# A change to a kernel

A Trainium2 kernel in Tile. Each change is traced through the code before it is run; then its result is given, and at the end why.

## The inputs

From the reference program:

~~~python
D_MODEL = 1024
BATCH = 1
SEQ = 1024
DEPTH = 1
N_MEM = 256
RET_HEADS = 4
RET_DV = D_MODEL // 2 // RET_HEADS
RET_DK = RET_DV // 2
RET_QK_W = RET_HEADS * RET_DK
RET_V_W = RET_HEADS * RET_DV
DIFF_HEADS = 4
DIFF_DH = D_MODEL // 2 // DIFF_HEADS // 2
DIFF_DV = 2 * DIFF_DH
DIFF_QK_W = DIFF_HEADS * 2 * DIFF_DH
DIFF_V_W = DIFF_HEADS * DIFF_DV
MIX_W = RET_V_W + DIFF_V_W
IN_COLS = 2 * RET_QK_W + 2 * RET_V_W + 2 * DIFF_QK_W + DIFF_V_W
XATTN_HEADS = 4
XATTN_DH = D_MODEL // XATTN_HEADS
D_FF = ((8 * D_MODEL // 3 + 127) // 128) * 128
RET_CHUNK = 128
Q_BLOCK = 128
ROPE_BASE = 10000.0
EPS = 1e-6
CHUNK = 64
N_MIXERS = 2
N_POOL_LAYERS = (DEPTH + N_MIXERS - 1) // N_MIXERS
N_GLA_LAYERS = DEPTH // N_MIXERS
POOL_WIDTH = D_MODEL
POOL_WINDOWS = (2, 4, 8, 16)
POOL_GROUPS = len(POOL_WINDOWS)
POOL_GROUP_DIM = POOL_WIDTH // POOL_GROUPS
GLA_HEADS = 4
GLA_KEY_WIDTH = D_MODEL // 2
GLA_VALUE_WIDTH = D_MODEL
GLA_HEAD_K = GLA_KEY_WIDTH // GLA_HEADS
def setup_inputs(seed=0):
    out = dict(first_inputs(seed))
    for name, value in second_inputs(seed + 1).items():
        if name != "x":
            out[name + "_2"] = value
    return out
def setup_inputs(seed=0):
    import zlib
    import numpy as np
    out = dict(_drawn_inputs(seed))
    spreads = {}
    factors = {'ffn1_norm': 4.518,
     'ret_out_norm': 7.858,
     'diff_lq1': 7.277,
     'diff_lk1': 8.0,
     'diff_out_norm': 5.625,
     'xattn_norm': 8.0,
     'mem_norm': 8.0,
     'ffn2_norm': 7.998,
     'norm_w_2': 4.281,
     'pool_group_b_2': 5.313,
     'final_norm_w_2': 7.99,
     'diff_lq2': 8.0,
     'diff_lk2': 8.0}
    for name, (base, spread) in spreads.items():
        noise = np.random.default_rng([zlib.crc32(name.encode()), seed]).standard_normal(out[name].shape)
        drawn = base * np.exp(spread * noise) if base else spread * noise
        out[name] = __import__('jax').numpy.asarray(drawn.astype(out[name].dtype))
    for name, factor in factors.items():
        out[name] = (out[name] * factor).astype(out[name].dtype)
    return out
~~~

## The kernel

This version passes the check below.

~~~python
import math
from contextlib import ExitStack
import numpy as np
import concourse.bass as bass
import concourse.tile as tile
from concourse import mybir
from concourse._compat import with_exitstack
F32 = mybir.dt.float32
F32R = mybir.dt.float32r
I32 = mybir.dt.int32
AF = mybir.ActivationFunctionType
ALU = mybir.AluOpType
AX = mybir.AxisListType.X
P = 128
D = 1024
S = 1024
NK = D // P
MEM0 = 4
X0 = 0
NPRE = 2
XA = 5
H2 = 512
NF = 22
NM = 256
EPS = 1e-6
GAINS = ["ffn1_norm", "mix_norm", "xattn_norm", "mem_norm", "ffn2_norm", "final_norm",
         "norm_w_2", "pool_group_b_2", "pool_scale_2", "final_norm_w_2"]
@with_exitstack
def block_kernel(ctx: ExitStack, tc: tile.TileContext, a: dict, out: bass.AP):
    nc = tc.nc
    V, A, T, G = nc.vector, nc.scalar, nc.tensor, nc.gpsimd
    const = ctx.enter_context(tc.tile_pool(name="const", bufs=1))
    sb = ctx.enter_context(tc.tile_pool(name="sb", bufs=1))
    ps = ctx.enter_context(tc.tile_pool(name="ps", bufs=1, space=bass.MemoryType.PSUM))
    dr = ctx.enter_context(tc.tile_pool(name="dr", bufs=1, space=bass.MemoryType.DRAM))
    cnt = [0]
    def nm(s):
        cnt[0] += 1
        return f"{s}_{cnt[0]}"
    TAGS = {"raw": 2, "A": 4, "B": 4, "g": 5, "acc": 4}
    ROLES = {"raw": "raw", "acc": "acc",
             "m": "A", "u2": "g",
             "g": "g", "hA": "A", "hB": "B",
             "p": "A", "aT": "B", "v": "B", "tab": "B", "tp": "g", "qs": "g", "oh": "acc",
             "xo": "A", "xp": "A", "xq": "B", "kv": "g",
             "pl": "A", "y": "B", "u": "g"}
    def pt(role, shape, dt=F32):
        tag = ROLES.get(role, role)
        return sb.tile([P] + shape, dt, tag=tag, bufs=TAGS[tag], name=nm(role))
    def b4(shape, dt=F32R):
        return sb.tile([P] + shape, dt, tag="b4", bufs=24, name=nm("b4"))
    def nt(shape=[H2], dt=F32):
        return sb.tile([P] + shape, dt, tag="nt", bufs=3, name=nm("nt"))
    def ty(n, dt=F32):
        tag, bufs = ("ty", 24) if n <= 4 else ("tz", 6)
        return sb.tile([P, n], dt, tag=tag, bufs=bufs, name=nm(tag))
    def acc_tile():
        return sb.tile([P, H2], F32, tag="acc", bufs=TAGS["acc"], name=nm("acc"))
    def rs_tile(n=H2):
        return sb.tile([P, n], F32, tag="rs", bufs=2, name=nm("rs"))
    def w4():
        return sb.tile([P, 1024], F32R, tag="w", bufs=10, name=nm("w"))
    def sc2():
        return ps.tile([P, 2, H2], F32, tag="sc", bufs=2, name=nm("sc"))
    def mm1():
        return ps.tile([P, H2], F32, tag="mm", bufs=2, name=nm("mm"))
    def ax1():
        return ps.tile([P, H2], F32, tag="ax", bufs=2, name=nm("ax"))
    def dram(shape, dt=F32):
        n = nm("dr")
        return dr.tile(shape, dt, tag=n, name=n)
    def dma(dst, src):
        dst, src = (t.bitcast(F32) if t.dtype == F32R else t for t in (dst, src))
        nc.sync.dma_start(dst, src)
    def cload(name, shape, pool=const):
        t = pool.tile(shape, F32, tag=name, name=name + "_sb")
        dma(t, a[name])
        return t
    def split(hi, lo, src):
        A.activation(hi, src, AF.Copy)
        V.tensor_tensor(lo, src, hi.bitcast(F32), op=ALU.subtract)
    def load_raw(src, role="raw"):
        r = pt(role, [1024])
        dma(r, src)
        return r
    def load_w(src, r=None):
        if r is None:
            r = load_raw(src)
        hi, lo = w4(), w4()
        split(hi, lo, r)
        return hi, lo
    def wcol(w, c):
        return w[0][:, tsl(c)], w[1][:, tsl(c)]
    PASS = ((0, 0), (0, 1), (1, 0))
    def mm3(o, pairs):
        n = len(pairs)
        for i, (w, x) in enumerate(pairs):
            for j, (p, q) in enumerate(PASS):
                T.matmul(o, w[p], x[q], start=(i == 0 and j == 0), stop=(i == n - 1 and j == 2))
    def rsqrt(v, n):
        i, y, t = ty(n, I32), ty(n), ty(n)
        V.tensor_scalar(i, v.bitcast(I32), 1, None, op0=ALU.arith_shift_right)
        V.tensor_scalar(y.bitcast(I32), i, -1.0, 1597463007.0, op0=ALU.mult, op1=ALU.add)
        for _ in range(3):
            V.scalar_tensor_tensor(t, v, -0.5, y, op0=ALU.mult, op1=ALU.mult)
            V.tensor_tensor(t, t, y, op=ALU.mult)
            V.scalar_tensor_tensor(y, t, 1.5, y, op0=ALU.add, op1=ALU.mult)
        return y
    def sums(acc, n, pin=False):
        o = ax1()
        for j, t in enumerate(acc):
            for i in range(n):
                x = T.matmul(o[:, j * n + i:j * n + i + 1], t[:, tsl(i)], inv, start=True, stop=True)
                if pin:
                    tc.keep_in_program_order(x)
        return o
    def rows(y, n, both=False):
        o = ax1()[:, :n * P]
        for t in range(n):
            tc.keep_in_program_order(T.matmul(o[:, tsl(t)], y[:, t:t + 1].to_broadcast([P, P]), ident, start=True, stop=True))
        r = rs_tile(n * P)
        A.activation(r, o, AF.Copy)
        return (r, o) if both else r
    def weave(a, na, b, nb):
        ia = ib = 0
        while ia < na or ib < nb:
            if ib >= nb or (ia < na and ia * nb <= ib * na):
                next(a, None)
                ia += 1
            else:
                next(b, None)
                ib += 1
        for g in (a, b):
            for _ in g:
                pass
    def sl(h):
        return slice(h * H2, (h + 1) * H2)
    def tsl(t):
        return slice(t * P, (t + 1) * P)
    gains = cload("gains", [P, 80])
    ones = const.tile([P, P], F32, tag="ones", name="ones")
    V.memset(ones, 1.0)
    inv = const.tile([P, 1], F32, tag="inv", name="inv")
    V.memset(inv, 1.0 / D)
    def gcol(name, d):
        c = GAINS.index(name) * 8 + d
        return gains[:, c:c + 1]
    class Norm:
        def __init__(self, gain, first=None):
            self.gain, self.first = gain, first
            self.t = [[None] * NK, [None] * NK]
            self.acc = [[None, None], [None, None]]
            self._rs = [None, None]
            self.rs1 = [None, None]
            self._nat = [None, None]
        def add(self, h, d, x, sq_pool=False):
            t = self.t[h][d] = b4([2, H2])
            g = self.gain(d)
            A.activation(t[:, 0, :], x, AF.Copy, scale=g)
            V.scalar_tensor_tensor(t[:, 1, :], x, g, t[:, 0, :].bitcast(F32), op0=ALU.mult, op1=ALU.subtract)
            q = nt() if d else acc_tile()
            if sq_pool:
                G.tensor_tensor(q, x, x, op=ALU.mult)
            else:
                A.activation(q, x, AF.Square)
            if d == 0:
                self.acc[h][0] = q
            if self.first:
                f = self.first(d)
                if d == 0:
                    acc = self.acc[h][1] = acc_tile()
                    V.tensor_scalar(acc, q, f, None, op0=ALU.mult)
                else:
                    acc = self.acc[h][1]
                    V.scalar_tensor_tensor(acc, q, f, acc, op0=ALU.mult, op1=ALU.add)
            if d:
                G.tensor_tensor(self.acc[h][0], self.acc[h][0], q, op=ALU.add)
        def nat_rs(self, h):
            if self._nat[h] is None:
                o = sums([t for t in self.acc[h] if t is not None], 4)
                n = 8 if self.first else 4
                v = ty(n)
                V.tensor_scalar(v[:, 0:4], o[:, 0:4], EPS, None, op0=ALU.add)
                if self.first:
                    V.scalar_tensor_tensor(v[:, 4:8], v[:, 0:4], EPS, o[:, 4:8], op0=ALU.mult, op1=ALU.add)
                y = rsqrt(v, n)
                z = sb.tile([P, n], F32, tag="rsn", bufs=3, name=nm("rsn"))
                V.tensor_copy(z, y)
                self.rs1[h] = z[:, 0:4]
                self._nat[h] = z[:, n - 4:n]
            return self._nat[h]
        def rs(self, h):
            if self._rs[h] is None:
                self._rs[h] = rows(self.nat_rs(h), 4)
            return self._rs[h]
        def nat(self, tt):
            return self.nat_rs(tt // 4)[:, tt % 4:tt % 4 + 1]
        def x(self, k, h, c=slice(0, H2)):
            t = self.t[h][k]
            return t[:, 0, c], t[:, 1, c]
    def nat_group(src, gi, xs, ntt, evac):
        w = [load_w(src[gi, q]) for q in range(4)]
        for tt in range(ntt):
            o = mm1()
            n = 0
            for k in range(NK):
                x = xs(k, tt)
                for p, q in ((0, 0), (1, 0), (0, 1)):
                    T.matmul(o, x[q], w[k // 2][p][:, (k % 2) * H2:(k % 2 + 1) * H2], start=(n == 0), stop=(n == 23))
                    n += 1
            evac(tt, o)
            yield
    def run(g):
        for _ in g:
            pass
    xT = [[None] * 4 for _ in range(2)]
    def xt(h, d):
        return xT[h][d // 2][:, d % 2, :]
    kT_d = dram([NK, 2, P, NM])
    v_d = dram([2, 2, P, D])
    memT = [b4([4, NM], F32) for _ in range(2)]
    wk_raw, wk0 = {}, (w4(), w4())
    r = pt("raw", [1024])
    mhi, mlo = [pt("m", [4, NM], F32R) for _ in range(2)], [pt("m", [4, NM], F32R) for _ in range(2)]
    for i in range(4):
        if i < 2:
            dma(r[:, sl(i)], a["wk"][0][:, sl(i)])
            split(wk0[0][:, sl(i)], wk0[1][:, sl(i)], r[:, sl(i)])
        dma(memT[i // 2][:, i % 2 * 2:i % 2 * 2 + 2], a["memT"][2 * i:2 * i + 2].rearrange("k p t -> p k t"))
        for k in (2 * i, 2 * i + 1):
            x = memT[k // 4][:, k % 4, :]
            g = gcol("mem_norm", k)
            hi, lo = mhi[k // 4][:, k % 4, :], mlo[k // 4][:, k % 4, :]
            A.activation(hi, x, AF.Copy, scale=g)
            V.scalar_tensor_tensor(lo, x, g, hi.bitcast(F32), op0=ALU.mult, op1=ALU.subtract)
    ident = cload("ident", [P, P])
    for t in range(1, 1 + NPRE):
        wk_raw[t] = load_raw(a["wk"][t], "raw" if t < 2 else "aT")
    def xm(k, c):
        return mhi[k // 4][:, k % 4, c], mlo[k // 4][:, k % 4, c]
    def mem_gen():
        macc = acc_tile()[:, :NM]
        for k in range(NK):
            x = memT[k // 4][:, k % 4, :]
            q = nt([NM]) if k else macc
            G.tensor_tensor(q, x, x, op=ALU.mult)
            if k:
                G.tensor_tensor(macc, macc, q, op=ALU.add)
        def evac(t, o):
            f = pt("u2", [2, NM])
            V.tensor_tensor(f, o.rearrange("p (t m) -> p t m", t=2), mrs.unsqueeze(1).to_broadcast([P, 2, NM]), op=ALU.mult)
            hi, lo = pt("u2", [2, NM], F32R), pt("u2", [2, NM], F32R)
            split(hi, lo, f)
            dma(kT_d[t:t + 2, 0].rearrange("t p m -> p t m"), hi)
            dma(kT_d[t:t + 2, 1].rearrange("t p m -> p t m"), lo)
        prev = None
        for t in range(0, NK, 2):
            o = mm1()
            for i in range(2):
                w = load_w(a["wk"][t + i], wk_raw.get(t + i)) if t + i else wk0
                mm3(o[:, i * NM:(i + 1) * NM], [(wcol(w, k), xm(k, slice(0, NM))) for k in range(NK)])
                if i == 0:
                    if t == 2:
                        o1 = sums([macc], 2, True)
                        mv = ty(2)
                        V.tensor_scalar(mv, o1[:, 0:2], EPS, None, op0=ALU.add)
                        mrn = rsqrt(mv, 2)
                    yield
            if t == 2:
                mrs = rows(mrn, 2)
                evac(*prev)
            if t:
                evac(t, o)
            prev = t, o
            yield
        for g in range(4):
            w = [load_w(a["wv"][g, q]) for q in range(2)]
            hi, lo = pt("u2", [2, NM], F32R), pt("u2", [2, NM], F32R)
            for tt in range(2):
                o = mm1()[:, :NM]
                n = 0
                for k in range(NK):
                    x = xm(k, tsl(tt))
                    for p, q in ((0, 0), (1, 0), (0, 1)):
                        T.matmul(o, x[q], w[k // 4][p][:, (k % 4) * NM:(k % 4 + 1) * NM], start=(n == 0), stop=(n == 23))
                        n += 1
                r = mrn[:, tt:tt + 1]
                A.activation(hi[:, tt, :], o, AF.Copy, scale=r)
                V.scalar_tensor_tensor(lo[:, tt, :], o, r, hi[:, tt, :].bitcast(F32), op0=ALU.mult, op1=ALU.subtract)
            for hl, t in ((0, hi), (1, lo)):
                dma(v_d[:, hl, :, g * NM:(g + 1) * NM].rearrange("t p e -> p t e"), t)
            yield
    mem = mem_gen()
    def ffn(nrm, wg, wu, wd, finish, between=()):
        def gu(fs, hmajor, role):
            w = {}
            hid = {f: [] for f in fs}
            for f, h in [(f, h) for h in range(2) for f in fs] if hmajor else [(f, h) for f in fs for h in range(2)]:
                if f not in w:
                    w[f] = load_w(wg[f]), load_w(wu[f])
                o = sc2()
                nrm.nat_rs(h)
                for j in range(2):
                    mm3(o[:, j, :], [(wcol(w[f][j], k), nrm.x(k, h)) for k in range(NK)])
                g, u = pt("g", [H2]), pt("g", [H2])
                r = nrm.rs(h)
                V.tensor_tensor(g, o[:, 0, :], r, op=ALU.mult)
                A.activation(g, g, AF.Silu)
                V.tensor_tensor(u, o[:, 1, :], r, op=ALU.mult)
                V.tensor_tensor(u, u, g, op=ALU.mult)
                t = pt(role, [2, H2], F32R)
                split(t[:, 0, :], t[:, 1, :], u)
                hid[f].append((t[:, 0, :], t[:, 1, :]))
                if hmajor:
                    for fn in between[len(hid[fs[0]]) + len(hid[fs[1]]) - 1:][:1]:
                        fn()
            return [(load_w(wd[f]), hid[f]) for f in fs]
        def down(blk, last):
            for h in range(2):
                for d in range(NK):
                    o = mm1() if d % 2 else ax1()
                    mm3(o, [(wcol(w, d), hid[h]) for w, hid in blk])
                    V.scalar_tensor_tensor(xt(h, d), o, 0.5, xt(h, d), op0=ALU.mult, op1=ALU.add)
                    if last:
                        finish(h, d)
        prev = None
        for b in range(NF // 2):
            now = gu([2 * b, 2 * b + 1], b == 0, "hA" if b % 2 else "hB")
            if prev is not None:
                down(prev, False)
            prev = now
        down(prev, True)
    def finisher(nrm, spill=None):
        def finish(h, d):
            nrm.add(h, d, xt(h, d))
            if spill is not None:
                dma(spill[d][:, sl(h)], xt(h, d))
        return finish
    def load_xT(h, src, js=range(4)):
        for j in js:
            xT[h][j] = b4([2, H2], F32)
            for e in range(2):
                dma(xT[h][j][:, e, :], src[2 * j + e][:, sl(h)])
    n1 = Norm(lambda d: gcol("ffn1_norm", d))
    def x_in(h, js=range(4)):
        load_xT(h, a["xT"], js)
        for j in js:
            for d in (2 * j, 2 * j + 1):
                n1.add(h, d, xt(h, d), h == 1 and d % 2 == 0)
    def mem_next(n):
        for _ in range(n):
            next(mem, None)
    for i in range(MEM0):
        next(mem)
        if 0 <= i - X0 < 4:
            x_in(0, [i - X0])
    nmix = Norm(lambda d: gcol("mix_norm", d))
    xs1 = [dram([P, S]) for _ in range(NK)]
    ffn(n1, a["w1g"], a["w1u"], a["w1d"], finisher(nmix, xs1),
        (lambda: mem_next(3), lambda: (x_in(1), mem_next(1)), lambda: mem_next(1), lambda: mem_next(9)))
    nxa = Norm(lambda d: gcol("xattn_norm", d))
    cmask = cload("cmask", [P, P])
    dgain = const.tile([P, 4], F32, tag="dgain", name="dgain_sb")
    dma(dgain, a["dgain"])
    V.tensor_scalar(dgain, dgain, 0.8, None, op0=ALU.mult)
    lv = pt("qs", [4, 64])
    for i in range(4):
        dma(lv[:, i, :], a["dlam"][i].partition_broadcast(P))
    lam = const.tile([P, 4], F32, tag="lam", name="lam_sb")
    le = ty(2)
    for i in range(2):
        lp = pt("qs", [64])
        V.tensor_tensor(lp, lv[:, 2 * i, :], lv[:, 2 * i + 1, :], op=ALU.mult)
        V.tensor_reduce(le[:, i:i + 1], lp, axis=AX, op=ALU.add)
    le2 = ty(2)
    A.activation(le2, le, AF.Exp)
    V.tensor_tensor(lam[:, 0:1], le2[:, 1:2], le2[:, 0:1], op=ALU.subtract)
    V.tensor_scalar(lam[:, 1:2], lam[:, 0:1], -0.2, None, op0=ALU.add)
    neglam = lam[:, 1:2]
    def xmix(k, tt):
        return nmix.x(k, tt // 4, tsl(tt % 4))
    dv_d = dram([8, P, H2])
    def evac_dv(tt, o):
        f = pt("tp", [H2])
        A.activation(f, o, AF.Copy, scale=nmix.nat(tt))
        dma(dv_d[tt], f)
    yd_d = [dram([2, P, S]) for _ in range(4)]
    dqk_d = [[dram([2, P, S]) for _ in range(2)] for _ in range(4)]
    def diff_proj(hd):
        w = [load_w(a["win_t"][j * 4 + hd]) for j in range(2)]
        for h in range(2):
            for j in range(2):
                o = mm1()
                nmix.nat_rs(h)
                mm3(o, [(wcol(w[j], k), nmix.x(k, h)) for k in range(NK)])
                f = pt("tp", [H2])
                V.scalar_tensor_tensor(f, o, 0.125 if j == 0 else 1.0, nmix.rs(h), op0=ALU.mult, op1=ALU.mult)
                hi, lo = pt("tp", [H2], F32R), pt("tp", [H2], F32R)
                split(hi, lo, f)
                dma(dqk_d[hd][j][0, :, sl(h)], hi)
                dma(dqk_d[hd][j][1, :, sl(h)], lo)
                yield
    def diff_attn(hd):
        qd, kd = dqk_d[hd]
        def load(h):
            q, k1, k2 = b4([2, H2]), b4([2, H2]), b4([2, H2])
            for t, src in ((k1, (kd, 0, kd, 0)), (q, (qd, 0, qd, 1)), (k2, (kd, 1, kd, 1))):
                for i in range(2):
                    dma(t[i * 64:i * 64 + 64], src[2 * i][src[2 * i + 1], :, sl(h)].rearrange("(c p) t -> p c t", c=2))
            return q, k1, k2
        qk = [load(0), load(1)]
        v = pt("v", [8, P])
        dma(v, dv_d[:, :, tsl(hd)].rearrange("t p e -> p t e"))
        oh, ss = [None] * 2, [None] * 2
        def weights(half, il):
            w = (half * 4 + il + 1) * P
            r = ty(2)
            pr, sm = [], []
            for c in range(2):
                o = sc2().rearrange("p b n -> p (b n)")
                for b in range(half + 1):
                    n = max(min(w - b * H2, H2), 256)
                    for ki in (1, 2):
                        T.matmul(o[:, b * H2:b * H2 + n], qk[half][0][:, c, tsl(il)], qk[b][ki][:, c, :n],
                                 start=(ki == 1), stop=(ki == 2))
                V.tensor_tensor(o[:, w - P:w], o[:, w - P:w], cmask, op=ALU.add)
                m, s = ty(1), ty(1)
                V.tensor_reduce(m, o[:, :w], axis=AX, op=ALU.max, negate=True)
                p = pt("p", [S])
                A.activation(p[:, :w], o[:, :w], AF.Exp, bias=m, accum_out=s)
                V.reciprocal(r[:, c:c + 1], s)
                pr.append(p)
                sm.append(s)
            r1 = ty(1)
            V.tensor_scalar(r1, r[:, 1:2], sm[0], neglam, op0=ALU.mult, op1=ALU.mult)
            V.scalar_tensor_tensor(pr[0][:, :w], pr[1][:, :w], r1, pr[0][:, :w], op0=ALU.mult, op1=ALU.add)
            return pr[0], r
        def turn(half, il, p, r):
            i = half * 4 + il
            aT = pt("aT", [S])
            for j0 in range(0, i + 1, 4):
                nj = min(4, i + 1 - j0)
                o = ax1()
                for j in range(nj):
                    T.transpose(o[:, tsl(j)], p[:, tsl(j0 + j)], ident)
                A.activation(aT[:, j0 * P:(j0 + nj) * P], o[:, :nj * P], AF.Copy)
            return aT, r
        def values(half, il, aT, r):
            i = half * 4 + il
            if il == 0:
                oh[half], ss[half] = pt("oh", [4, P]), ty(4)
            oo = ax1()
            for j in range(i + 1):
                T.matmul(oo[:, :P], aT[:, tsl(j)], v[:, j, :], start=(j == 0), stop=(j == i))
            A.activation(oh[half][:, il, :], oo[:, :P], AF.Copy, scale=r[:, 0:1])
            q = pt("qs", [P])
            A.activation(q, oh[half][:, il, :], AF.Square, accum_out=ss[half][:, il:il + 1])
        def close(half, il):
            if il < 3:
                return
            vv = ty(4)
            V.tensor_scalar(vv, ss[half], 1.0 / P, EPS, op0=ALU.mult, op1=ALU.add)
            y = rsqrt(vv, 4)
            for il in range(4):
                t = oh[half][:, il, :]
                V.tensor_scalar(t, t, y[:, il:il + 1], None, op0=ALU.mult)
        def store(half, il):
            if il < 3:
                return
            o = ax1()
            for il in range(4):
                T.transpose(o[:, tsl(il)], oh[half][:, il, :], ident)
            hi, lo = nt([H2], F32R), nt([H2], F32R)
            A.activation(hi, o, AF.Copy, scale=dgain[:, hd:hd + 1])
            V.scalar_tensor_tensor(lo, o, dgain[:, hd:hd + 1], hi.bitcast(F32), op0=ALU.mult, op1=ALU.subtract)
            dma(yd_d[hd][0, :, sl(half)], hi)
            dma(yd_d[hd][1, :, sl(half)], lo)
        return weights, turn, values, close, store
    qk_d, rv_d = dram([8, P, H2]), dram([8, P, H2])
    def evac_qk(tt, o):
        t = pt("tp", [8, 2, 32])
        A.activation(t.rearrange("p h c d -> p (h c d)"), o, AF.Copy, scale=nmix.nat(tt))
        tab = pt("tab", [2, 8, 2, 32])
        dma(tab, a["rot"][tt])
        u = pt("tp", [8, 2, 32])
        for c in range(2):
            V.tensor_tensor(u[:, :, c, :], t[:, :, 1 - c, :], tab[:, 1, :, c, :], op=ALU.mult)
        V.tensor_tensor(t, t, tab[:, 0], op=ALU.mult)
        V.tensor_tensor(u, u, t, op=ALU.add)
        dma(qk_d[tt], u.rearrange("p h c d -> p (h c d)"))
    def evac_rv(tt, o):
        f = pt("tp", [H2])
        A.activation(f, o, AF.Copy, scale=nmix.nat(tt))
        dma(rv_d[tt], f)
    run(diff_proj(0))
    run(nat_group(a["win_n"], 3, xmix, 8, evac_dv))
    def attn_gen():
        units = [(hd, u) for hd in range(4) for u in range(8)]
        heads, x = {}, {}
        for n in range(len(units) + 4):
            for stage in range(5):
                m = n - stage
                if not 0 <= m < len(units):
                    continue
                hd, u = units[m]
                if hd not in heads:
                    heads[hd] = diff_attn(hd)
                half, il = u // 4, u % 4
                fn = heads[hd][stage]
                if stage == 0:
                    x[m] = fn(half, il)
                elif stage < 3:
                    x[m] = fn(half, il, *x[m])
                else:
                    fn(half, il)
            yield
    def proj_gen():
        yield from diff_proj(1)
        yield from diff_proj(2)
        yield from diff_proj(3)
        yield from nat_group(a["win_n"], 0, xmix, 8, evac_qk)
        yield from nat_group(a["win_n"], 1, xmix, 8, evac_rv)
    weave(attn_gen(), 36, proj_gen(), 28)
    rc = b4([2, H2], F32)
    rmask, rgain = rc[:, 0, :], rc[:, 1, :]
    dma(rgain, a["rgain"].partition_broadcast(P))
    dma(rmask, a["rmask"])
    gch = const.tile([P, 2], F32, tag="gch", name="gch_sb")
    dma(gch, a["gch"])
    qd2 = b4([2, 2, 2, P], F32)
    G.memset(qd2, 0.0)
    yr = [None, None]
    gts = [None] * 4
    def evac_rg(tt, o):
        if tt % 2 == 0:
            gts[tt // 2] = pt(("aT", "v", "tab", "aT")[tt // 2], [2, H2])
        f = gts[tt // 2][:, tt % 2, :]
        A.activation(f, o, AF.Silu, scale=nmix.nat(tt))
        V.tensor_tensor(f, f, rgain, op=ALU.mult)
    def ret_gen():
        qkv, kz, inn, os_ = [None] * 8, [None] * 8, [None] * 8, [None] * 8
        ss, R = [None, None], [None]
        def load(tt):
            qkv[tt] = pt("p", [2, H2])
            dma(qkv[tt][:, 0, :], qk_d[tt])
            dma(qkv[tt][:, 1, :], rv_d[tt])
        def turn(tt):
            o = ax1()
            for j in range(4):
                T.transpose(o[:, tsl(j)], qkv[tt][:, 0, tsl(j)], ident)
            qd = qd2[:, tt % 2]
            ov = o.rearrange("p (j n) -> p j n", n=P)
            V.tensor_copy(qd[0:64, :, 0, :], ov[0:64, 0:2, :])
            V.tensor_copy(qd[64:128, :, 1, :], ov[64:128, 0:2, :])
            kz[tt] = pt("tp", [256])
            A.activation(kz[tt], o[:, 256:512], AF.Copy)
        def inner(tt):
            qd = qd2[:, tt % 2]
            o = ax1()
            for j in range(2):
                T.matmul(o[:, j * 256:(j + 1) * 256], kz[tt][:, tsl(j)], qd[:, j].rearrange("p h n -> p (h n)"), start=True, stop=True)
            inn[tt] = pt("tp", [H2])
            V.tensor_tensor(inn[tt], o, rmask, op=ALU.mult)
        def outer(tt):
            half, tl = tt // 4, tt % 4
            qd = qd2[:, tt % 2]
            if tl == 0:
                ss[half] = ty(16)
            oo = sc2()[:, 0, :]
            for h in range(4):
                T.matmul(oo[:, tsl(h)], inn[tt][:, tsl(h)], qkv[tt][:, 1, tsl(h)], start=True, stop=(tt == 0))
                if tt > 0:
                    T.matmul(oo[:, tsl(h)], qd[:, h // 2, h % 2, :], R[0][:, h // 2, :], start=False, stop=True)
            if tt < 7:
                kv = ax1()
                Rn = pt("tp", [2, P])
                for j in range(2):
                    T.matmul(kv[:, j * 256:(j + 1) * 256], qkv[tt][:, 0, 256 + j * P:256 + (j + 1) * P],
                             qkv[tt][:, 1, j * 256:(j + 1) * 256], start=True, stop=True)
                    for c in range(2):
                        cs = slice(c * 64, c * 64 + 64)
                        src = kv[cs, j * 256 + c * P:j * 256 + (c + 1) * P]
                        if tt == 0:
                            V.tensor_copy(Rn[cs, j, :], src)
                        else:
                            V.scalar_tensor_tensor(Rn[cs, j, :], R[0][cs, j, :], gch[cs, j:j + 1], src, op0=ALU.mult, op1=ALU.add)
                R[0] = Rn
            os_[tt] = acc_tile()
            A.activation(os_[tt], oo, AF.Copy)
            for h in range(4):
                q = pt("qs", [P])
                A.activation(q, os_[tt][:, tsl(h)], AF.Square, accum_out=ss[half][:, tl * 4 + h:tl * 4 + h + 1])
        def close(tt):
            half, tl = tt // 4, tt % 4
            if tl < 3:
                return
            yr[half] = [(b4([2, H2]), b4([2, H2])) for _ in range(2)]
            vv = ty(16)
            V.tensor_scalar(vv, ss[half], 1.0 / P, EPS, op0=ALU.mult, op1=ALU.add)
            y = rsqrt(vv, 16)
            for tt in range(tt - 3, tt + 1):
                for h in range(4):
                    c = (tt % 4) * 4 + h
                    V.scalar_tensor_tensor(os_[tt][:, tsl(h)], os_[tt][:, tsl(h)], y[:, c:c + 1], gts[tt // 2][:, tt % 2, tsl(h)],
                                           op0=ALU.mult, op1=ALU.mult)
        def store(tt):
            half = tt // 4
            for tt in range(tt - 3, tt + 1):
                o = ax1()
                for h in range(4):
                    T.transpose(o[:, tsl(h)], os_[tt][:, tsl(h)], ident)
                for j in range(2):
                    hi, lo = yr[half][j]
                    src = o[:, j * 256:(j + 1) * 256].rearrange("p (h n) -> p h n", n=P)
                    A.activation(hi[:, :, tsl(tt % 4)], src, AF.Copy)
                    V.tensor_tensor(lo[:, :, tsl(tt % 4)], src, hi[:, :, tsl(tt % 4)].bitcast(F32), op=ALU.subtract)
        stages = (load, turn, inner, outer, close)
        for n in range(8 + len(stages) - 1):
            for i in reversed(range(len(stages))):
                if 0 <= n - i < 8:
                    stages[i](n - i)
                    if i == 4 and (n - i) % 4 == 3:
                        yield
                        store(n - i)
            yield
    def proj_add(pieces, xs, h, d, o):
        mm3(o, [(wcol(w, d), x) for w, x in zip(pieces, xs)])
        V.tensor_tensor(xt(h, d), o, xt(h, d), op=ALU.add)
    def yd_load(h):
        yd = []
        for hd in range(4):
            t = b4([2, H2])
            for hl in range(2):
                dma(t[:, hl, :], yd_d[hd][hl, :, sl(h)])
            yd.append((t[:, 0, :], t[:, 1, :]))
        load_xT(h, xs1)
        return yd
    def out_gen():
        yield from nat_group(a["win_n"], 2, xmix, 8, evac_rg)
        w = [load_w(a["wout"][4 + j]) for j in range(4)]
        for h in range(2):
            yd = yd_load(h)
            for d in range(NK):
                proj_add(w, yd, h, d, mm1())
                if d % 2:
                    yield
    weave(ret_gen(), 14, out_gen(), 16)
    fin = finisher(nxa)
    wo_r = [load_w(a["wout"][j]) for j in range(4)]
    for h in range(2):
        for d in range(NK):
            proj_add(wo_r, [(yr[h][j // 2][0][:, j % 2, :], yr[h][j // 2][1][:, j % 2, :]) for j in range(4)],
                     h, d, mm1() if d % 2 else ax1())
            fin(h, d)
    nf2 = Norm(lambda d: gcol("ffn2_norm", d))
    fin2 = finisher(nf2)
    wq, wo, kts, vts, xq, xo = {}, {}, {}, {}, {}, {}
    def xa_q(n):
        hd, h = n // 2, n % 2
        if h == 0:
            wq[hd] = [load_w(a["wq"][2 * hd + j]) for j in range(2)]
        xq[n] = []
        for j in range(2):
            t = pt("xq", [2, H2], F32R)
            o = mm1()
            nxa.nat_rs(h)
            mm3(o, [(wcol(wq[hd][j], k), nxa.x(k, h)) for k in range(NK)])
            f = nt()
            V.scalar_tensor_tensor(f, o, 1.0 / 16, nxa.rs(h), op0=ALU.mult, op1=ALU.mult)
            split(t[:, 0, :], t[:, 1, :], f)
            xq[n].append(t)
            yield
    def xa_attn(n):
        hd, h = n // 2, n % 2
        if h == 0:
            kts[hd], vts[hd] = [], []
            for hl in range(2):
                k = pt("kv", [2, NM], F32R)
                dma(k, kT_d[2 * hd:2 * hd + 2, hl].rearrange("j p m -> p j m"))
                v = pt("kv", [2, NM], F32R)
                dma(v, v_d[:, hl, :, hd * NM:(hd + 1) * NM].rearrange("t p e -> p t e"))
                kts[hd].append(k), vts[hd].append(v)
        kt, vt, q = kts[hd], vts[hd], xq[n]
        pT = [pt("xp", [2, H2], F32R) for _ in range(2)]
        def weights(tp):
            o = sc2()
            m, s, r = ty(2), ty(2), ty(2)
            for e in range(2):
                t = tsl(tp * 2 + e)
                i = 0
                for j in range(2):
                    for x, y in PASS:
                        T.matmul(o[:, 0, e * NM:(e + 1) * NM], q[j][:, x, t], kt[y][:, j, :], start=(i == 0), stop=(i == 5))
                        i += 1
            V.tensor_reduce(m, o[:, 0, :].rearrange("p (e m) -> p e m", e=2), axis=AX, op=ALU.max, negate=True)
            p = nt([2, NM])
            for e in range(2):
                A.activation(p[:, e, :], o[:, 0, e * NM:(e + 1) * NM], AF.Exp, bias=m[:, e:e + 1], accum_out=s[:, e:e + 1])
            V.reciprocal(r, s)
            for e in range(2):
                V.tensor_scalar(p[:, e, :], p[:, e, :], r[:, e:e + 1], None, op0=ALU.mult)
            return p
        def turn(tp, p):
            o = ax1()
            for e in range(2):
                for mt in range(2):
                    T.transpose(o[:, mt * 256 + e * P:mt * 256 + (e + 1) * P], p[:, e, tsl(mt)], ident)
            dst = slice(tp * 256, tp * 256 + 256)
            src = o.rearrange("p (m t) -> p m t", m=2)
            A.activation(pT[0][:, :, dst], src, AF.Copy)
            V.tensor_tensor(pT[1][:, :, dst], src, pT[0][:, :, dst].bitcast(F32), op=ALU.subtract)
        p0 = weights(0)
        yield
        p1 = weights(1)
        yield
        turn(0, p0)
        yield
        turn(1, p1)
        yield
        xo[n] = []
        for j in range(2):
            t = pt("xo", [2, H2], F32R)
            o = ax1()
            mm3(o, [((vt[0][:, mt, tsl(j)], vt[1][:, mt, tsl(j)]), (pT[0][:, mt, :], pT[1][:, mt, :])) for mt in range(2)])
            split(t[:, 0, :], t[:, 1, :], o)
            xo[n].append(t)
        yield
    def xa_o(n, last):
        hd, h = n // 2, n % 2
        if h == 0:
            wo[hd] = [load_w(a["wo"][2 * hd + j]) for j in range(2)]
        for d in range(NK):
            proj_add(wo[hd], [(t[:, 0, :], t[:, 1, :]) for t in xo[n]], h, d, mm1() if last and d % 2 else mm1())
            if last:
                fin2(h, d)
            yield
    run(xa_q(0))
    for n in range(8):
        def fill():
            if n < 7:
                yield from xa_q(n + 1)
            if n > 0:
                yield from xa_o(n - 1, n == 7)
        weave(xa_attn(n), XA, fill(), (2 if n < 7 else 0) + (8 if n else 0))
    run(xa_o(7, True))
    gfg = const.tile([P, 8], F32, tag="gfg", name="gfg_sb")
    V.tensor_tensor(gfg, gains[:, 40:48], gains[:, 48:56], op=ALU.mult)
    gf2 = const.tile([P, 8], F32, tag="gf2", name="gf2_sb")
    V.tensor_tensor(gf2, gains[:, 40:48], gains[:, 40:48], op=ALU.mult)
    npl = Norm(lambda d: gfg[:, d:d + 1], lambda d: gf2[:, d:d + 1])
    xs2 = [dram([P, S]) for _ in range(NK)]
    ffn(nf2, a["w2g"], a["w2u"], a["w2d"], finisher(npl, xs2))
    ptab = cload("ptab", [P, 64])
    yp = [[None] * NK, [None] * NK]
    ysp = [dram([P, 2, H2]) for _ in range(4)]
    def pool_weights(g):
        wg = [load_w(a["pin"][8 + 2 * g + j]) for j in range(2)]
        wu = [load_w(a["pin"][2 * g + j]) for j in range(2)]
        r = pt("raw", [1024])
        dma(r[:, :H2], a["gw"][g].rearrange("p k d -> p (k d)"))
        gw = w4()
        split(gw[:, :H2], gw[:, H2:], r[:, :H2])
        return wg, wu, [gw[:, c].rearrange("p (k d) -> p k d", k=2) for c in (sl(0), sl(1))]
    def pool_in(g, h, wg, wu, carry):
        o = sc2()
        npl.nat_rs(h)
        for j in range(2):
            mm3(o[:, j, :], [(wcol(wg[j], k), npl.x(k, h)) for k in range(NK)])
        rs = npl.rs(h)
        sg = [acc_tile(), acc_tile()]
        for j in range(2):
            V.tensor_tensor(sg[j], o[:, j, :], rs, op=ALU.mult)
            A.activation(sg[j], sg[j], AF.Silu)
        pooled = []
        for j in range(2):
            o = mm1()
            mm3(o, [(wcol(wu[j], k), npl.x(k, h)) for k in range(NK)])
            u = pt("u", [16 + H2])
            if h == 0:
                V.memset(u[:, 0:16], 0.0)
            else:
                V.tensor_copy(u[:, 0:16], carry[j])
            V.tensor_tensor(u[:, 16:], o, rs, op=ALU.mult)
            if h == 0:
                carry[j] = ty(16)
                V.tensor_copy(carry[j], u[:, H2:])
            s = u
            for l in range(g + 1):
                st = 1 << l
                s2 = pt("u", [16 + H2])
                lo = 2 * st - 1
                V.tensor_tensor(s2[:, lo:], s[:, lo:], s[:, lo - st:16 + H2 - st], op=ALU.add)
                s = s2
            pf = pt("u", [H2])
            V.scalar_tensor_tensor(pf, s[:, 16:], 1.0 / (2 << g), u[:, 16:], op0=ALU.mult, op1=ALU.subtract)
            if h == 0:
                V.tensor_tensor(pf[:, 0:16], s[:, 16:32], ptab[:, g * 16:(g + 1) * 16], op=ALU.mult)
                V.tensor_tensor(pf[:, 0:16], pf[:, 0:16], u[:, 16:32], op=ALU.subtract)
            t = pt("pl", [2, H2], F32R)
            split(t[:, 0, :], t[:, 1, :], pf)
            pooled.append((t[:, 0, :], t[:, 1, :]))
        return sg, pooled
    def pool_out(g, h, gw, sg, pooled):
        gh, gl = gw
        for j in range(2):
            ct = 2 * g + j
            o = ax1()
            mm3(o, [((gh[:, kt, tsl(j)], gl[:, kt, tsl(j)]), pooled[kt]) for kt in range(2)])
            V.scalar_tensor_tensor(sg[j], o, gcol("pool_group_b_2", ct), sg[j], op0=ALU.add, op1=ALU.mult)
            sc = gcol("pool_scale_2", ct)
            if ct < 4:
                t = b4([2, H2])
            elif h == 0:
                t = pt("y", [2, H2], F32R)
            else:
                t = pt("pl", [2, H2], F32R)
            A.activation(t[:, 0, :], sg[j], AF.Copy, scale=sc)
            V.scalar_tensor_tensor(t[:, 1, :], sg[j], sc, t[:, 0, :].bitcast(F32), op0=ALU.mult, op1=ALU.subtract)
            if h and ct >= 4:
                dma(ysp[ct - 4], t)
            yp[h][ct] = (t[:, 0, :], t[:, 1, :])
    prev = None
    for g in range(4):
        wg, wu, gw = pool_weights(g)
        carry = [None, None]
        for h in range(2):
            now = (g, h, gw) + pool_in(g, h, wg, wu, carry)
            if prev is not None:
                pool_out(*prev)
            prev = now
    r1, ysq, fw = {}, {}, {}
    def out_init(h):
        load_xT(h, xs2)
        if h:
            for ct in range(4, 8):
                t = b4([2, H2])
                dma(t, ysp[ct - 4])
                yp[1][ct] = (t[:, 0, :], t[:, 1, :])
    def out_proj(h, c0, n, d):
        c = slice(c0, c0 + n)
        if d not in fw:
            fw[d] = load_w(a["pout"][d])
        z = xt(h, d)[:, c]
        o = (mm1() if d % 2 else ax1())[:, :n]
        mm3(o, [(wcol(fw[d], k), (yp[h][k][0][:, c], yp[h][k][1][:, c])) for k in range(NK)])
        if h not in r1:
            r1[h] = rows(npl.rs1[h], 4)
        V.scalar_tensor_tensor(z, z, gcol("final_norm", d), r1[h][:, c], op0=ALU.mult, op1=ALU.mult)
        if c0 + n == H2:
            del fw[d]
        V.tensor_tensor(z, o, z, op=ALU.add)
        q = (nt() if d else acc_tile())[:, :n]
        A.activation(q, z, AF.Square)
        if d in (0, 6, 7):
            ysq[h, c0, d] = q
        else:
            G.tensor_tensor(ysq[h, c0, 0], ysq[h, c0, 0], q, op=ALU.add)
        if d >= 5:
            A.activation(z, z, AF.Copy, scale=gcol("final_norm_w_2", d))
    def out_norm(h, c0, n):
        m = n // P
        o = ax1()
        for i in range(m):
            for d in (0, 6, 7):
                T.matmul(o[:, i:i + 1], ysq[h, c0, d][:, tsl(i)], inv, start=(d == 0), stop=(d == 7))
        v = ty(m)
        V.tensor_scalar(v, o[:, :m], EPS, None, op0=ALU.add)
        return rsqrt(v, m)
    def out_store(h, c0, n, y):
        y = rows(y, n // P, True)
        c = slice(c0, c0 + n)
        for j in (0, 3, 1, 2):
            for d in (2 * j, 2 * j + 1):
                z = xt(h, d)[:, c]
                if d >= 5:
                    G.tensor_tensor(z, z, y[0], op=ALU.mult)
                else:
                    V.scalar_tensor_tensor(z, z, gcol("final_norm_w_2", d), y[1], op0=ALU.mult, op1=ALU.mult)
            cc = slice(h * H2 + c0, h * H2 + c0 + n)
            (nc.sync if j < 2 or not c0 else A).dma_start(out[2 * j:2 * j + 2, :, cc].rearrange("d p s -> p d s"), xT[h][j][:, :, c])
    Q2 = H2 // 2
    out_init(0)
    out_proj(0, 0, H2, 0)
    pool_out(*prev)
    for d in range(1, NK):
        out_proj(0, 0, H2, d)
    out_init(1)
    for d in range(NK + 3):
        if d < NK:
            out_proj(1, 0, Q2, d)
        if d == 1:
            y = out_norm(0, 0, H2)
        if d == 2:
            out_store(0, 0, H2, y)
        if d == NK:
            y = out_norm(1, 0, Q2)
        if d >= 3:
            out_proj(1, Q2, Q2, d - 3)
        if d == NK:
            out_store(1, 0, Q2, y)
    out_store(1, Q2, Q2, out_norm(1, Q2, Q2))
def _tables():
    f = np.float32
    lg = np.log(1.0 - 2.0 ** (-5.0 - np.arange(4, dtype=np.float64)))
    n = np.arange(P)
    inv = 1.0 / (10000.0 ** (np.arange(0, 64, 2, dtype=f) / f(64)))
    ang = (np.arange(S, dtype=f)[:, None] * inv[None, :].astype(f)).astype(f)
    cos, sin = np.cos(ang.astype(np.float64)), np.sin(ang.astype(np.float64))
    rot = np.zeros((8, P, 2, 8, 2, 32))
    for h in range(4):
        qs = np.exp((n + 1.0) * lg[h])
        ks = 0.125 * np.exp((P - 1.0 - n) * lg[h])
        for b, sc in ((0, qs), (1, ks)):
            for t in range(8):
                c, s = cos[t * P:(t + 1) * P], sin[t * P:(t + 1) * P]
                for z in range(2):
                    rot[t, :, 0, b * 4 + h, z] = c * sc[:, None]
                    rot[t, :, 1, b * 4 + h, z] = (s if z else -s) * sc[:, None]
    rmask = np.zeros((P, 4, P))
    gch = np.zeros((P, 2))
    for h in range(4):
        rmask[:, h] = np.where(n[:, None] <= n[None, :], np.exp(-P * lg[h]), 0.0)
        gch[(h % 2) * 64:(h % 2) * 64 + 64, h // 2] = np.exp(P * lg[h])
    cmask = np.where(n[:, None] >= n[None, :], 0.0, -1e30)
    ptab = np.zeros((P, 4, 16))
    for g in range(4):
        ptab[:, g] = 1.0 / np.minimum(np.arange(1, 17), 2 << g)
    return {"rot": rot.reshape(8, P, 2, 8, 2, 32).astype(f), "rmask": rmask.reshape(P, H2).astype(f),
            "gch": gch.astype(f), "cmask": cmask.astype(f), "ptab": ptab.reshape(P, 64).astype(f),
            "ident": np.eye(P, dtype=f)}
def _layout(i):
    c = np.ascontiguousarray
    def cols(w):
        k, n = w.shape
        return c(w.reshape(NK, P, n // P, P).transpose(2, 1, 0, 3)).reshape(n // P, P, 1024)
    def groups(w):
        k, n = w.shape
        return c(w.reshape(4, 2, P, n // H2, H2).transpose(3, 0, 2, 1, 4)).reshape(n // H2, 4, P, 1024)
    def rows(w):
        return c(w.reshape(-1, P, 1024))
    i = {k: np.asarray(v) for k, v in i.items()}
    r = dict(_tables())
    r["gains"] = c(np.concatenate([i[n].reshape(NK, P) for n in GAINS]).T)
    r["memT"] = c(i["mem"][0].T).reshape(NK, P, NM)
    r["xT"] = c(i["x"][0].T).reshape(NK, P, S)
    wkv = i["xattn_wkv"][0]
    r["wk"] = cols(wkv[:, :D])
    r["wv"] = c(wkv[:, D:].reshape(2, 4, P, 4, NM).transpose(3, 0, 2, 1, 4)).reshape(4, 2, P, 1024)
    for j in ("1", "2"):
        r[f"w{j}g"], r[f"w{j}u"] = cols(i[f"ffn{j}_w_gate"][0]), cols(i[f"ffn{j}_w_up"][0])
        r[f"w{j}d"] = rows(i[f"ffn{j}_w_down"][0])
    win = i["w_in"][0]
    r["win_t"] = cols(win[:, 1536:2560])
    r["win_n"] = groups(np.concatenate([win[:, :1536], win[:, 2560:]], axis=1))
    r["rgain"] = c(i["ret_out_norm"].reshape(512))
    r["dgain"] = c(i["diff_out_norm"].reshape(4, P).T)
    r["dlam"] = c(np.concatenate([i["diff_lq1"], i["diff_lk1"], i["diff_lq2"], i["diff_lk2"]]))
    r["wout"], r["wq"], r["wo"] = rows(i["w_out"][0]), cols(i["xattn_wq"][0]), rows(i["xattn_wo"][0])
    r["pin"], r["pout"] = cols(i["pool_in_w_2"][0]), cols(i["pool_out_w_2"][0])
    r["gw"] = c(i["pool_group_w_2"][0].reshape(4, 2, P, 256).transpose(0, 2, 1, 3))
    return r
def kernel(**inputs):
    import concourse.bacc as bacc
    from concourse.bass_utils import run_bass_kernel_spmd
    nc = bacc.Bacc("TRN2", target_bir_lowering=False, num_devices=1)
    arrays, args = {}, {}
    for name, v in _layout(inputs).items():
        arrays[f"in_{name}"] = v
        args[name] = nc.dram_tensor(f"in_{name}", v.shape, mybir.dt.from_np(v.dtype), kind="ExternalInput").ap()
    out = nc.dram_tensor("out_0", (NK, P, S), F32, kind="ExternalOutput").ap()
    with tile.TileContext(nc) as tc:
        block_kernel(tc, args, out)
    r = run_bass_kernel_spmd(nc, [arrays], core_ids=[0])
    return np.ascontiguousarray(r.results[0]["out_0"].reshape(D, S).T).reshape(1, S, D)
~~~

## The check

Each version is built for the chip and then run in the instruction-level simulator with its race detector on. The run must end, and the outputs must be finite and agree with the reference within bounds. A version can fail by a data race, a semaphore race, a deadlock, NaN or inf, wrong values, a read of memory that it has not written, or a refusal by the build. The simulator fills memory that was never written with NaN and refuses most reads of bytes that still belong to an earlier tile. Tile gives a tile its slot at its first write; tiles of one tag take their slots in the order in which the code first writes them, while other ready work may be reordered; a deadlock over slots is found when the kernel is built.

## Change 1, to the kernel above

~~~diff
--- before.py
+++ after.py
@@ -1,4 +1,3 @@
-import math
 from contextlib import ExitStack
 import numpy as np
 import concourse.bass as bass
@@ -138,8 +137,6 @@
     def tsl(t):
         return slice(t * P, (t + 1) * P)
     gains = cload("gains", [P, 80])
-    ones = const.tile([P, P], F32, tag="ones", name="ones")
-    V.memset(ones, 1.0)
     inv = const.tile([P, 1], F32, tag="inv", name="inv")
     V.memset(inv, 1.0 / D)
     def gcol(name, d):
@@ -357,7 +354,7 @@
     nmix = Norm(lambda d: gcol("mix_norm", d))
     xs1 = [dram([P, S]) for _ in range(NK)]
     ffn(n1, a["w1g"], a["w1u"], a["w1d"], finisher(nmix, xs1),
-        (lambda: mem_next(3), lambda: (x_in(1), mem_next(1)), lambda: mem_next(1), lambda: mem_next(9)))
+        (lambda: mem_next(4), lambda: (x_in(1), mem_next(1)), lambda: mem_next(1), lambda: mem_next(9)))
     nxa = Norm(lambda d: gcol("xattn_norm", d))
     cmask = cload("cmask", [P, P])
     dgain = const.tile([P, 4], F32, tag="dgain", name="dgain_sb")
@@ -520,7 +517,7 @@
         yield from diff_proj(3)
         yield from nat_group(a["win_n"], 0, xmix, 8, evac_qk)
         yield from nat_group(a["win_n"], 1, xmix, 8, evac_rv)
-    weave(attn_gen(), 36, proj_gen(), 28)
+    weave(attn_gen(), 36, proj_gen(), 29)
     rc = b4([2, H2], F32)
     rmask, rgain = rc[:, 0, :], rc[:, 1, :]
     dma(rgain, a["rgain"].partition_broadcast(P))
~~~

### Trace

1. The hunks, in order.
   - `import math` goes.
   - `ones` goes: a 128x128 F32 tile in pool `const`, and its memset.
   - The first `between` hook runs `mem_next(4)`, not 3. This moves generator work over tags `w`, `raw`, `mm`, `g`.
   - `weave(attn_gen(), 36, proj_gen(), 29)`, not 28. This shifts the interleave over `g`, `B`, `ax`, `mm` and DRAM `dqk_d`.

2. Names. No `math.` expression is printed in the body. `ones` has no reader: `sums` multiplies by `inv`, `rows` by `ident`. Its own tag is freed, so no other slot changes. Both removals close.

3. Steps of `mem_gen`. Each of t=0,2,4,6 yields twice (8), then g=0..3 yields once each: 12. `MEM0 = 4` consumes steps 1-4. Before the change, hook 1 took 5-7, hook 2 took 8, hook 3 took 9, hook 4 the rest. Now hook 1 takes 5-8, hook 2 takes 9 (wv group 0), hook 3 takes 10, hook 4 takes 11-12 and the end. `next(mem, None)` tolerates exhaustion. All `kT_d` and `v_d` stores are still emitted before cross-attention.

4. Hook 1. Step 8 loads `wk[7]`, finishes `mm3(o[:, i * NM:...])` and calls `evac(6, o)`. `mrs` was made at step 4, so it is written before use, and its `rs` slot is released earlier. Tag `w` holds f0's 4 tiles, and the wk pairs rotate through 6. This closes.

5. Does hook 2 overfill `w`? Order `[(f, h) for h in range(2) for f in fs]` is (f0,h0), (f1,h0), (f0,h1), (f1,h1). After the second, f0 and f1 each keep 4 tiles for h=1. Old hook 2 added wk7's 2 tiles: 10 of 10. New hook 2 runs `w = [load_w(a["wv"][g, q]) for q in range(2)]`, 4 tiles: 12 against 10. In strict program order the second wv pair would find no slot, because f0's last reads are the later (f0,h1) matmuls.

6. Is that a cycle? The wv[1] pair waits for an f0 release, which needs the (f0,h1) matmuls. They read f0 weights already written, `n1` operands from `x_in(1)` (traced before the memory step), and an `sc` tile.
   - The third `sc` slot needs (f0,h0) evacuated. Its `g`, `u` and rows are written earlier in their tags.
   - - `nrm.nat_rs(1)` uses `ax`, `ty`, `tz` and `rsn`, none first written by wv group 0.
   - No new `w` or `raw` tile is first written by (f0,h1).
   
   So those matmuls are ready work that may go ahead of the blocked wv matmuls, and nothing there waits on wv.

7. Do later tags close a cycle? wv group 0's `hi, lo` use tag `g` before (f0,h1)'s `g, u`, so that evacuation waits for wv group 0. The f0 weights are released by the matmuls alone, not by the evacuation, so wv[1] gets its slots first. `rows` for h=1 is kept in program order, but it is traced after the (f0,h1) matmuls and returns no edge to them. Even the first wv pair can drain: tt=1 has a second `mm` slot, and its k=0..3 matmuls need only that pair.

8. Data in `x_in(1)`. Tag `b4` has 24 slots: 14 taken (2 `memT`, 4 `xT`, 8 norm), then 12 more. `memT` is last read by the squares in the first memory step, so 2 return. This order is unchanged.

9. Hooks 3 and 4. At hook 3 f0 is past its last use; f1 holds 4 and wv group 0 holds 4, leaving 2 for the first pair of group 1. The other pair waits for group 0, which depends on nothing later. Hook 4 and the `wd` loads follow a drained f1. `mhi`, `mlo` in tag `A` are still last read in hook 4, before `hA` at b=1.

10. The weave. `proj_gen` yields 4+4+4+8+8 = 28; the 29th `next(b, None)` finishes it harmlessly. Head 1 opens at ia=8, needing ib*36 >= 232, so ib=7; `diff_proj(1)` ends at 4. Head 2 at ia=16 needs ib=13 against 8. Head 3 at ia=24 needs ib=20 against 12. Every `dqk_d` write precedes its read.

11. Slots in the new interleave. In `B`, two `v` and two `aT` can fill 4, and `tab` then waits for an `aT`, freed by `values` matmuls that need only an `ax` bank. `evac_qk`'s held `t` in `g` does not block those matmuls. No return edge appears.

12. Forecast. The riskiest change is twelve `w` tiles overlapping in program order. The (f0,h1) matmuls of step 6 break the apparent cycle, provided the scheduler moves them up. A slot deadlock at build is the remaining risk; values and races look unaffected, so a pass is favoured.

Verdict before the run: it passes the check (chance of passing: 62 in 100).

### Result

The version passed the check.

## Why change 1 passed

A near version deadlocked:

~~~text
DeadlockException: Deadlock detected!
Tile rs_144_765 (needed by I-766, InstActivation from kernel.py::122) is waiting for a slot of tag 'rs' of pool 'sb' (bufs=2); all of that tag's slots are held by rs_52_316, rs_88_448.
Tile w_180_1018 (needed by I-1020, InstActivation from kernel.py::80) is waiting for a slot of tag 'w' of pool 'sb' (bufs=10); all of that tag's slots are held by w_157_872, w_158_873, w_160_878, w_161_879, w_167_942, w_168_943, w_170_948, w_171_949, w_177_1012, w_178_1013.
Tile mm_165_911 (needed by I-912, InstMatmult from kernel.py::285) is waiting for a slot of tag 'mm' of pool 'ps' (bufs=2); all of that tag's slots are held by mm_130_655, mm_164_884.
[cut]
~~~

From that version to this one:

~~~diff
--- before.py
+++ after.py
@@ -1,3 +1,2 @@
-import math
 from contextlib import ExitStack
 import numpy as np
@@ -139,6 +138,4 @@
         return slice(t * P, (t + 1) * P)
     gains = cload("gains", [P, 80])
-    ones = const.tile([P, P], F32, tag="ones", name="ones")
-    V.memset(ones, 1.0)
     inv = const.tile([P, 1], F32, tag="inv", name="inv")
     V.memset(inv, 1.0 / D)
@@ -358,5 +355,5 @@
     xs1 = [dram([P, S]) for _ in range(NK)]
     ffn(n1, a["w1g"], a["w1u"], a["w1d"], finisher(nmix, xs1),
-        (lambda: mem_next(2), lambda: (x_in(1), mem_next(1)), lambda: mem_next(1), lambda: mem_next(9)))
+        (lambda: mem_next(4), lambda: (x_in(1), mem_next(1)), lambda: mem_next(1), lambda: mem_next(9)))
     nxa = Norm(lambda d: gcol("xattn_norm", d))
     cmask = cload("cmask", [P, P])
@@ -521,5 +518,5 @@
         yield from nat_group(a["win_n"], 0, xmix, 8, evac_qk)
         yield from nat_group(a["win_n"], 1, xmix, 8, evac_rv)
-    weave(attn_gen(), 36, proj_gen(), 28)
+    weave(attn_gen(), 36, proj_gen(), 29)
     rc = b4([2, H2], F32)
     rmask, rgain = rc[:, 0, :], rc[:, 1, :]
~~~

It holds because the last reader of `mrs` is traced before the second FFN norm row needs a slot. Tag `rs` has `bufs=2`. `mrs` takes one; `nrm.rs(0)` takes the other and is needed through the whole FFN. `nrm.rs(1)`, first written in (f0,h1), needs the slot of `mrs`, whose last read is `evac(6, o)` in memory step 8. `mem_next(4)` traces steps 5 to 8 in hook 1, so the slot comes free first.

The near version's `mem_next(2)` puts step 7 in hook 2 and step 8 in hook 3, after (f0,h1). Counting the `nm` calls makes `rs_144` that row, `rs_52` `mrs`, `rs_88` `nrm.rs(0)` and `mm_130` the t=6 accumulator. Likely the cycle closes through tag `g`: `V.tensor_tensor(g, o[:, 0, :], r, op=ALU.mult)` waits for `rs_144`, and `f = pt("u2", [2, NM])` of `evac(6)` comes behind that tile in the same tag. The rule, from the check's text, is that tiles of one tag are first written in code order. The printed part of the message shows no wait on `g`. The waits of `mm_165` and `w_180`, both in wv groups, are consequences.

The new `w` crowding is also safe: (f0,h1)'s matmuls release f0's four tiles without needing wv.

On a chip. No chip run of this version is shown, and a pass in the simulator leaves that open.

The trace in hindsight. The verdict was reached mainly through tag `w`: steps 5 to 7 rightly count 12 tiles against 10 and show that f0's weights are released by matmuls which do not wait on wv. The near version's cycle starts at tag `rs`, which the trace covers only in step 4's clause "its `rs` slot is released earlier"; that is true here, but the two-slot limit and the third row were not counted.

Step 6 is false in "uses `ax`, `ty`, `tz` and `rsn`": `n1` has no `first`, so n is 4 and `ty(4)` takes tag `ty`; `tz` is not used. The conclusion stands.

Step 12's remaining risk, a slot deadlock at build, is settled by the pass, as is step 11's claim that no return edge appears.

To carry over. When generator work is moved between hooks, find the last reader of each tile in a two-slot tag and check that for at least one of the two it is traced before the third tile's first write, or, if for neither, that no dependency and no second tag orders such a reader behind the waiting work.
